# A change to a kernel

A Trainium2 kernel in raw Bass. Each change is traced through the code before it is run; then its result is given, and at the end why.

## The inputs

From the reference program:

~~~python
D_MODEL = 1024
BATCH = 1
SEQ = 256
DEPTH = 2
RMS_EPS = 1e-6
L2_EPS = 1e-6
NEG_INF = -1e30
DN_HEADS = 4
DN_HEAD_DIM = 128
DN_WIDTH = DN_HEADS * DN_HEAD_DIM
DN_CONV = 4
DN_CHUNK = 64
SC_GROUPS = 4
SC_WIDTH = SC_GROUPS * 128
SC_CONV = 3
SWA_Q_HEADS = 16
SWA_KV_HEADS = 2
SWA_HEAD_DIM = 64
SWA_WINDOW = 128
SWA_BLOCK = 128
FFN_DIM = 3584
N_EXPERTS = 8
TOP_K = 2
EXPERT_DIM = 3584
EVEN_IN_SIZES = (DN_WIDTH, DN_WIDTH, DN_WIDTH,
                 DN_WIDTH,
                 DN_HEADS, DN_HEADS,
                 SC_WIDTH, SC_WIDTH, SC_WIDTH)
EVEN_IN = sum(EVEN_IN_SIZES)
EVEN_MIX = DN_WIDTH + SC_WIDTH
ODD_IN_SIZES = (SWA_Q_HEADS * SWA_HEAD_DIM, SWA_KV_HEADS * SWA_HEAD_DIM, SWA_KV_HEADS * SWA_HEAD_DIM)
ODD_IN = sum(ODD_IN_SIZES)
ODD_MIX = SWA_Q_HEADS * SWA_HEAD_DIM
kernel_name = "hybrid_deltanet_shortconv_swa_moe"
_drawn_inputs = setup_inputs
def setup_inputs(seed: int = 0) -> dict:
    key = jax.random.key(seed)
    ks = iter(jax.random.split(key, 32))
    f32 = jnp.float32
    ne = (DEPTH + 1) // 2
    no = DEPTH // 2
    def dense(shape, fan_in):
        return jax.random.normal(next(ks), shape, f32) * (fan_in ** -0.5)
    def gain(shape):
        return 1.0 + 0.05 * jax.random.normal(next(ks), shape, f32)
    x = jax.random.normal(next(ks), (BATCH, SEQ, D_MODEL), f32)
    a_init = jax.random.uniform(next(ks), (ne, DN_HEADS), f32, 1.0, 16.0)
    dt = jnp.exp(jax.random.uniform(next(ks), (ne, DN_HEADS), f32,
                                    float(np.log(1e-3)), float(np.log(1e-1))))
    return {
        "x": x,
        "ev_norm1": gain((ne, D_MODEL)),
        "ev_w_in": dense((ne, D_MODEL, EVEN_IN), D_MODEL),
        "ev_conv_qkv": dense((ne, DN_CONV, 3 * DN_WIDTH), DN_CONV),
        "ev_a_log": jnp.log(a_init),
        "ev_dt_bias": dt + jnp.log(-jnp.expm1(-dt)),
        "ev_o_norm": gain((ne, DN_HEAD_DIM)),
        "ev_conv_sc": dense((ne, SC_CONV, SC_WIDTH), SC_CONV),
        "ev_w_out": dense((ne, EVEN_MIX, D_MODEL), EVEN_MIX),
        "ev_norm2": gain((ne, D_MODEL)),
        "ev_ffn_w1": dense((ne, D_MODEL, FFN_DIM), D_MODEL),
        "ev_ffn_w3": dense((ne, D_MODEL, FFN_DIM), D_MODEL),
        "ev_ffn_w2": dense((ne, FFN_DIM, D_MODEL), FFN_DIM),
        "od_norm1": gain((no, D_MODEL)),
        "od_w_in": dense((no, D_MODEL, ODD_IN), D_MODEL),
        "od_q_norm": gain((no, SWA_HEAD_DIM)),
        "od_k_norm": gain((no, SWA_HEAD_DIM)),
        "od_sinks": 0.5 * jax.random.normal(next(ks), (no, SWA_Q_HEADS), f32),
        "od_w_out": dense((no, ODD_MIX, D_MODEL), ODD_MIX),
        "od_norm2": gain((no, D_MODEL)),
        "od_router": dense((no, D_MODEL, N_EXPERTS), D_MODEL),
        "od_moe_w1": dense((no, N_EXPERTS, D_MODEL, EXPERT_DIM), D_MODEL),
        "od_moe_w3": dense((no, N_EXPERTS, D_MODEL, EXPERT_DIM), D_MODEL),
        "od_moe_w2": dense((no, N_EXPERTS, EXPERT_DIM, D_MODEL), EXPERT_DIM),
    }
def setup_inputs(seed=0):
    import zlib
    import numpy as np
    out = dict(_drawn_inputs(seed))
    spreads = {}
    factors = {'od_q_norm': 2.837, 'od_k_norm': 2.747, 'od_sinks': 16.594}
    for name, (base, spread) in spreads.items():
        noise = np.random.default_rng([zlib.crc32(name.encode()), seed]).standard_normal(out[name].shape)
        drawn = base * np.exp(spread * noise) if base else spread * noise
        out[name] = __import__('jax').numpy.asarray(drawn.astype(out[name].dtype))
    for name, factor in factors.items():
        out[name] = (out[name] * factor).astype(out[name].dtype)
    return out
~~~

## The kernel

This version passes the check below. Parts that the changes do not touch are left out, as marked.

~~~python
from contextlib import ExitStack
import numpy as np
import concourse.bass as bass
from concourse import mybir
F32 = mybir.dt.float32
F32R = mybir.dt.float32r
I32 = mybir.dt.int32
ALU = mybir.AluOpType
ACT = mybir.ActivationFunctionType
AX = mybir.AxisListType
P = 128
D = 1024
T = 256
TT = T // P
KD = D // P
H = 4
GW = 512
F = 3584
NF = F // GW
FC = GW // P
NE = 8
CAP = P
QH, KVH, HD = 16, 2, 64
GRP = QH // KVH
UNIT = KD * GW
HALF = UNIT // 2
NS = 3
EPS = 1e-6
NEG = -1e30
LEVELS = 7
U_Q, U_K, U_V, U_CG, U_XIN, U_BG, U_Z, U_OUT0, U_FFN = 0, 1, 2, 3, 4, 5, 6, 7, 9
U_IN1 = U_FFN + 3 * NF
U_OUT1 = U_IN1 + 3
U_ROUTER = U_OUT1 + 2
U_MOE = U_ROUTER + 1
U_PASS = 3 * NF * NE
# ... lines 37 to 59 left out
def build_program(nc, a, out):
    with ExitStack() as ctx:
# ... lines 62 to 102 left out
        Achunk = view(raw[0], TT * GW, TT, H, P)
        zs = ar(6180, H, T)
        ysc = ar(7204, H, T)
        cgx = ar(8228, H, 2 + T)
# ... lines 107 to 114 left out
        rr = sm(320, 2, TT, H)
# ... lines 116 to 139 left out
        convw, scw = sm(116, 3 * H, 4), sm(164, H, 3)
# ... lines 141 to 145 left out
        ps = [ctx.enter_context(nc.psum_tensor(f"ps{n}", [P, GW], F32)) for n in range(8)]
        H1, H3, TP, Y = ps[0:2], ps[2:4], ps[4:6], ps[6:8]
        def heads(t):
            return t[:, :].rearrange("p (h i) -> p h i", i=P)
        def pairs(t):
            return t[:, :].rearrange("p (k t) -> p k t", k=2)
        raw_full = sem("raw_full0 raw_full1 raw_full2")
        hi_ready, lo_ready, unit_used = sem("hi_ready lo_ready unit_used")
        dve_step, = sem("dve_step")
# ... lines 155 to 163 left out
            def link(ins):
                steps["dve"] += 1
                ins.then_inc(dve_step, 1)
                dve.wait_ge(dve_step, steps["dve"])
            return link
        def load(sp, u, s, dst, src):
            if not (isinstance(u, int) and u < NS):
                sp.wait_ge(lo_ready, 2 * (u - NS + 1))
            sp.dma_start(dst, src).then_inc(raw_full[s], 16)
        def split_hi(act, u, s, n, size=UNIT):
            act.wait_ge(raw_full[s], 16 * (n + 1))
            if not (isinstance(u, int) and u < NS):
                act.wait_ge(unit_used, u - NS + 1)
            for h in range(2):
                part = slice(h * size // 2, (h + 1) * size // 2)
                act.copy(whi[s][:, part], raw[s][:, part]).then_inc(hi_ready, 1)
        def split_lo(dve, u, s, size=UNIT, halves=(0, 1)):
            for h in halves:
                part = slice(h * size // 2, (h + 1) * size // 2)
                dve.wait_ge(hi_ready, 2 * u + h + 1)
                dve.tensor_tensor(wlo[s][:, part], raw[s][:, part], whi[s][:, part].bitcast(F32),
                                  ALU.subtract).then_inc(lo_ready, 1)
# ... lines 186 to 207 left out
        def act_norm(act, n, src, between=()):
# ... lines 209 to 211 left out
            act.activation(rs, ss, ACT.Sqrt).then_inc(n_rt, 1)
            for work in between:
                work()
            for b in range(4):
                act.wait_ge(hT_ps, 4 * n + b + 1)
                act.copy(hThi[:, 2 * b:2 * b + 2, :], pairs(ps[b])).then_inc(hThi_ready, 1)
        def dve_norm(dve, n, link, before=(), between=()):
# ... lines 219 to 221 left out
            dve.tensor_scalar(ss, ss, 1.0 / D, EPS, ALU.mult, ALU.add).then_inc(n_ms, 1)
# ... lines 223 to 267 left out
        def first_loads(sp, u0, w1, w3, order=(0, 1, 2)):
# ... lines 269 to 280 left out
        def act_silu(act, tiles, u, g):
            act.wait_ge(unit_used, u + 1)
# ... lines 283 to 286 left out
        def act_aT(act, g):
            act.wait_ge(aT_ps, g - 2 * NF + 1)
            act.copy(aThi[:, 0], heads(TP[0])).then_inc(aThi_ready, 1)
        def dve_gate(dve, tiles, u, g):
            dve.wait_ge(unit_used, u + 1)
# ... lines 292 to 294 left out
        def dve_aT(dve, g):
            dve.wait_ge(aThi_ready, g + 1)
            dve.tensor_tensor(aTlo[:, 0], heads(TP[0]), aThi[:, 0].bitcast(F32), ALU.subtract).then_inc(aTlo_ready, 1)
        def pe_up(pe, u, s, to):
            tokens_by_columns(pe, u, to[:, :], 0, s=s, left=(xghi, xglo)).then_inc(unit_used, 1)
        def pe_turn(pe, g):
            pe.wait_ge(a_ready, g + 1)
            for c in range(FC):
                ins = pe.transpose(TP[0][:, c * P:c * P + P], actf[:, 0, c * P:c * P + P], ident)
            ins.then_inc(aT_ps, 1)
# ... lines 305 to 321 left out
        PROJ = [ps[4:6], ps[6:8], ps[0:2]]
# ... lines 323 to 326 left out
        PAIR = [slice(0, 2), slice(2, 4)]
        NAT = [4, 5, 2, 3]
        BLOCKS = [(t, b) for t in range(TT) for b in range(2)]
        brow_taken, tap_ready = sem("brow_taken tap_ready")
        with nc.Block() as block:
            @block.sync
            def _(sp):
                sp.dma_start(xres[:, :, :], a["x"][0].rearrange("(t p) d -> p t d", p=P)).then_inc(x_in, 16)
                sp.dma_start(gain, a["ev_norm1"].to_broadcast([P, D])).then_inc(gain_in, 16)
                for u in range(U_FFN):
                    load(sp, u, u % NS, *even_unit(u))
                first_loads(sp, U_FFN, ffn_col(w1f), ffn_col(w3f), order=(1, 2, 0))
            @block.scalar
            def _(act):
# ... lines 341 to 351 left out
                def take(n, dst):
                    act.wait_ge(unit_used, n + 1)
                    for b in range(2):
                        act.copy(dst[:, PAIR[b], :], pairs(PROJ[BANKS[n]][b])).then_inc(proj_taken, 1)
# ... lines 356 to 361 left out
                for n in range(3):
                    take(n, conv_in[n][:, :, 3:3 + T])
                    act.wait_ge(proj_taken, 2 * n + 2)
# ... lines 365 to 368 left out
                take(3, cgx[:, :, 2:2 + T])
                hi_u(act, U_Z)
                for n, x in enumerate((Q, K)):
                    act.wait_ge(conv_done, n + 1)
                    act.activation(x, x, ACT.Silu).then_inc(silu_done, 1)
                for n, x in enumerate((Q, K)):
                    act.wait_ge(silu_done, n + 1)
# ... lines 376 to 388 stand in the diff
                act.wait_ge(unit_used, 7)
                for b in range(2):
                    act.activation(zs[:, PAIR[b], :], pairs(PROJ[2][b]), ACT.Silu).then_inc(proj_taken, 1)
                for t, b in BLOCKS:
                    act.wait_ge(tri_init, 2 * t + b + 1)
                    act.copy(Tm[t][:, PAIR[b]], heads(ps[4 + 2 * t + b])[:, PAIR[0]]).then_inc(T_ready, 1)
                for n in range(1, LEVELS):
                    for t, b in BLOCKS:
                        act.wait_ge(m1_ps, 4 * (n - 1) + 2 * t + b + 1)
                        act.copy(M1[t][:, PAIR[b]], heads(ps[2 * t + b])[:, PAIR[0]]).then_inc(m1_ready, 1)
                act.wait_ge(u_ps, 1)
                act.copy(Vn[:, 0], heads(ps[0])).then_inc(u_ready, 1)
                act.wait_ge(u_ps, 3)
                act.copy(wT, heads(ps[2])).then_inc(u_ready, 1)
                act.wait_ge(s1_ps, 1)
                act.copy(S1, heads(ps[3])).then_inc(s1_ready, 1)
                for t in range(TT):
# ... lines 406 to 408 left out
                    act.activation(om[:, t, :], om[:, t, :], ACT.Sqrt).then_inc(o_rt, 1)
                act.wait_ge(row_ps, 6)
                act.dma_start(xres[:, :, :], a["x"][0].rearrange("(t p) d -> p t d", p=P)).then_inc(x_again, 16)
                act.wait_ge(mix_ready, 2)
                for n, x in enumerate((Q, ysc)):
# ... lines 414 to 419 left out
            def _(dve):
# ... lines 421 to 423 left out
                dve.memset(cgx[:, :, 0:2], 0.0).then_inc(pads, 1)
# ... lines 425 to 445 left out
                for n in range(8, 0, -1):
                    link(dve.scalar_tensor_tensor(t6, t6, 1.0 / (2 * n + 1), t5, ALU.add, ALU.mult))
                link(dve.scalar_tensor_tensor(t6, t6, 1.0, t4, ALU.add, ALU.mult))
                link(dve.tensor_scalar(pre, pre, 0.0, None, ALU.max))
                link(dve.scalar_tensor_tensor(t6, t6, 2.0, pre, ALU.mult, ALU.add))
                link(dve.scalar_tensor_tensor(gdec, t6, -1.0, over_heads(alog, TT), ALU.mult, ALU.mult))
                link(dve.tensor_scalar(eb, eb, 1.0, None, ALU.add))
# ... lines 453 to 461 left out
                def conv(dst, src, w, taps):
                    if taps == 3:
                        for c in range(H):
                            dve.tensor_scalar(dst[:, c, :], src[:, c, 0:T], w[:, c, 0:1], None, ALU.mult).then_inc(dve_step, 1)
                        steps["dve"] += H
                        dve.wait_ge(dve_step, steps["dve"])
                    for j in range(1, taps):
                        for c in range(H):
                            ins = dve.scalar_tensor_tensor(dst[:, c, :], src[:, c, j:j + T], w[:, c, j:j + 1],
                                                           dst[:, c, :], ALU.mult, ALU.add)
                            if j < taps - 1:
                                ins.then_inc(dve_step, 1)
                        if j < taps - 1:
                            steps["dve"] += H
                            dve.wait_ge(dve_step, steps["dve"])
                    return ins
                for n, x in enumerate((Q, K, V)):
                    dve.wait_ge(tap_ready, H * n + H)
                    conv(x, conv_in[n], convw[:, H * n:H * n + H], 4).then_inc(conv_done, 1)
                    if n < 2:
                        lo_u(dve, U_XIN + n)
                dve.wait_ge(proj_taken, 8)
                dve.wait_ge(unit_used, 5)
                for b in range(2):
# ... lines 486 to 491 stand in the diff
                    link(dve.tensor_tensor(attnT[:, t], heads(ps[2 + t]), along(Gc[:, t, :], P), ALU.subtract))
# ... lines 493 to 509 stand in the diff
                link(dve.tensor_tensor(kd, kd, rk[:, 0, :], ALU.mult))
                link(dve.tensor_scalar(so, rq, float(P) ** -0.5, None, ALU.mult))
                link(dve.tensor_tensor(so2, so, so, ALU.mult))
                link(dve.tensor_scalar(so2, so2, 1.0 / P, None, ALU.mult))
                for t in range(TT):
# ... lines 515 to 527 stand in the diff
                    dve.tensor_tensor(dst, heads(ps[NAT[n]]), along(scale, P), ALU.mult).then_inc(nat_ready, 1)
                dve.wait_ge(brow_taken, 2)
                dve.wait_ge(lev_in, 16)
                def off(n, t, b):
                    return dve.tensor_tensor(Aoff[t][:, PAIR[b]], Achunk[:, t, PAIR[b]], over_heads(lev[:, n], 2),
                                             ALU.mult)
                for t in range(TT):
                    dve.wait_ge(kk_ps, 2 * t + 1)
                    link(dve.tensor_tensor(Achunk[:, t], heads(ps[NAT[2 * t]]), Achunk[:, t], ALU.mult))
                    for b in range(2):
                        link(off(0, t, b))
                        dve.tensor_tensor(Bm[t][:, PAIR[b]], over_heads(ident, 2), Aoff[t][:, PAIR[b]],
                                          ALU.subtract).then_inc(B_ready, 1)
                for t in range(TT):
                    dve.wait_ge(kk_ps, 2 * t + 2)
                    dve.tensor_tensor(attnT[:, t], heads(ps[NAT[2 * t + 1]]), attnT[:, t], ALU.mult).then_inc(kk_taken, 1)
# ... lines 544 to 546 left out
                dve.wait_ge(eG_ready, 1)
                dve.tensor_tensor(Q[:, :, P:T], Q[:, :, P:T], eG, ALU.mult).then_inc(qdec_ready, 1)
                for n in range(1, LEVELS):
# ... lines 550 to 553 left out
                    if 2 <= n <= 5:
                        u = U_OUT0 + n // 4
                        split_lo(dve, u, u % NS, halves=(n % 2,))
                    for t, b in BLOCKS:
                        j = 4 * (n - 1) + 2 * t + b
                        dve.wait_ge(upd_ps, j + 1)
                        if n < LEVELS - 1:
                            dve.wait_ge(T_ready, j + 1)
                            dve.tensor_tensor(Tm[t][:, PAIR[b]], Tm[t][:, PAIR[b]], heads(ps[4 + 2 * t + b])[:, PAIR[0]],
                                              ALU.subtract).then_inc(T_ready, 1)
                        dve.wait_ge(B_ready, j + 1)
                        dve.tensor_tensor(Bm[t][:, PAIR[b]], Bm[t][:, PAIR[b]], heads(ps[4 + 2 * t + b])[:, PAIR[1]],
                                          ALU.subtract).then_inc(B_ready, 1)
                dve.wait_ge(u_ps, 2)
                link(dve.tensor_copy(Vn[:, 1], heads(ps[1])))
                dve.wait_ge(ws_ps, 1)
                dve.tensor_tensor(Vn[:, 1], Vn[:, 1], heads(ps[5]), ALU.subtract).then_inc(vnew_ready, 1)
                dve.wait_ge(proj_taken, 14)
                for t in range(TT):
                    dve.wait_ge(o_ssq, t + 1)
                    link(dve.tensor_tensor(om[:, t, :], ps[7][:, t * H:t * H + H], so2[:, t, :], ALU.mult))
                    dve.tensor_scalar(om[:, t, :], om[:, t, :], EPS, None, ALU.add).then_inc(o_ms, 1)
                    x = Q[:, :, t * P:t * P + P]
                    link(dve.scalar_tensor_tensor(x, heads(O[t]), onorm, zs[:, :, t * P:t * P + P], ALU.mult, ALU.mult))
# ... lines 578 to 581 left out
                for t in range(TT):
                    dve.wait_ge(row_ps, 5 + t)
                    x = Q[:, :, t * P:t * P + P]
                    dve.tensor_tensor(x, x, heads(ps[t]), ALU.mult).then_inc(mix_ready, 1)
                for n, x in enumerate((Q, ysc)):
# ... lines 587 to 591 left out
                for n in range(4):
# ... lines 593 to 595 left out
                    dve.wait_ge((out_ps, unit_used)[t], (h + 1, U_OUT0 + h + 1)[t])
                    x = xres[:, t, h * GW:h * GW + GW]
                    dve.tensor_tensor(x, x, ps[n][:, :], ALU.add).then_inc(out_added, 1)
            @block.tensor
            def _(pe):
# ... lines 601 to 605 left out
                for k in range(KD):
                    ins = product(pe, ps[1][0:2 * H, 0:T], wh[:, k], wl[:, k], hThi[:, k, :], hTlo[:, k, :],
                                  k == 0, k == KD - 1)
                ins.then_inc(ab_done, 1)
# ... lines 610 to 616 stand in the diff
                        ch = slice(c * P, c * P + P)
                        to = pairs(PROJ[BANKS[n]][c // 2])[:, c % 2, :]
                        for k in range(KD):
                            ins = product(pe, to, wh[:, k, ch], wl[:, k, ch], hThi[:, k, :], hTlo[:, k, :],
                                          k == 0, k == KD - 1)
                    ins.then_inc(unit_used, 1)
                def rows(n0, bank):
                    for n in range(TT):
                        pe.wait_ge(row_ready, n0 + n + 1)
                        pe.matmul(ps[bank + n][:, :], ones, rowbuf[n].rearrange("p h i -> p (h i)"), start=True,
                                  stop=True).then_inc(row_ps, 1)
                project(0)
# ... lines 629 to 633 left out
                project(1)
# ... lines 635 to 638 left out
                for n in range(2, 5):
                    project(n)
                    if n == 3:
                        rows(0, 2)
# ... lines 643 to 645 left out
                        for h in range(H):
                            at = 64 + (n * TT + t) * H + h
                            ins = pe.matmul(ps[0][:, at:at + 1], sq[n][:, h, t * P:t * P + P], ones[:, 0:1],
                                            start=True, stop=True)
# ... lines 650 to 663 stand in the diff
                    tok = slice(t * P, t * P + P)
                    for h in range(H):
# ... lines 666 to 673 stand in the diff
                    for h in range(2):
                        ins = pe.transpose(heads(ps[4 + 2 * t + b])[:, h, :], Bm[t][:, 2 * b + h], ident)
                    ins.then_inc(tri_init, 1)
                pe.wait_ge(proj_taken, 14)
                for n in range(1, LEVELS):
                    for t, b in BLOCKS:
# ... lines 680 to 682 left out
                        for h in range(2):
                            ins = pe.matmul(heads(ps[2 * t + b])[:, h, :], Aoff[t][:, 2 * b + h], Tm[t][:, 2 * b + h],
                                            start=True, stop=True)
                        ins.then_inc(m1_ps, 1)
                    for t, b in BLOCKS:
# ... lines 688 to 690 left out
                        if n < LEVELS - 1:
                            for h in range(2):
                                pe.matmul(heads(ps[4 + 2 * t + b])[:, h, :], Bm[t][:, 2 * b + h], M1[t][:, 2 * b + h],
                                          start=True, stop=True)
                        for h in range(2):
                            ins = pe.matmul(heads(ps[4 + 2 * t + b])[:, 2 + h, :], M1[t][:, 2 * b + h], Bm[t][:, 2 * b + h],
                                            start=True, stop=True)
                        ins.then_inc(upd_ps, 1)
                for t in range(TT):
                    pe.wait_ge(B_ready, 4 * (LEVELS - 1) + 2 * t + 2)
                    for h in range(H):
                        ins = pe.matmul(heads(ps[t])[:, h, :], Bm[t][:, h], Vn[:, t, h], start=True, stop=True)
                    ins.then_inc(u_ps, 1)
                for h in range(H):
                    ins = pe.matmul(heads(ps[2])[:, h, :], KN[:, 1, h], Bm[1][:, h], start=True, stop=True)
                ins.then_inc(u_ps, 1)
                pe.wait_ge(u_ready, 1)
                for h in range(H):
                    ins = pe.matmul(heads(ps[3])[:, h, :], KN[:, 0, h], Vn[:, 0, h], start=True, stop=True)
                ins.then_inc(s1_ps, 1)
                for h in range(H):
                    ins = pe.matmul(heads(O[0])[:, h, :], Vn[:, 0, h], attnT[:, 0, h], start=True, stop=True)
# ... lines 713 to 715 left out
                for h in range(H):
                    ins = pe.matmul(heads(ps[5])[:, h, :], wT[:, h], S1[:, h], start=True, stop=True)
# ... lines 718 to 732 left out
                for h in range(2):
                    u = U_OUT0 + h
                    for t in range(TT):
                        ins = tokens_by_columns(pe, u, ps[2 * h + t][:, :], t)
                        ins.then_inc((out_ps, unit_used)[t], 1)
        with nc.Block() as block:
# ... lines 739 to 751 left out
            def _(act):
                act_norm(act, 1, (out_added, 4))
                act_silu(act, TT, u0, 0)
                def round_gated(i):
                    act.wait_ge(unit_used, u0 + 3 * i + 2)
# ... lines 757 to 759 left out
                with act.Fori(1, NF) as i:
                    w1, w3, w2 = unit_of(i)
# ... lines 762 to 774 left out
            def _(dve):
                link = linker(dve)
                dve_norm(dve, 1, link)
                def add_y(i, part):
                    for n in part:
# ... lines 780 to 782 left out
                        else:
                            dve.wait_ge(unit_used, down_unit(i) + 1)
# ... lines 785 to 787 left out
                        dve.tensor_tensor(x, x, Y4[n][:, :], ALU.add).then_inc(y_added, 1)
# ... lines 789 to 799 left out
                def step(i, last):
                    w1, w3, w2 = unit_of(i)
                    split_lo(dve, w3, 0)
                    split_gated(i - 1)
                    split_lo(dve, w2, 1)
                    split_lo(dve, w1 + 3, 2)
                    gate(i, w3)
                    if last:
                        split_gated(i)
                    add_y(i - 1, range(4))
# ... lines 810 to 820 left out
            def _(pe):
                pe_norm(pe, 1)
                def up(u, s, to, fresh=None):
# ... lines 824 to 833 left out
                    ins.then_inc(unit_used, 1)
                def down_step(i, s):
# ... lines 836 to 839 left out
                    for n in range(4):
# ... lines 841 to 847 left out
                        ins.then_inc(y_done if n < 3 else unit_used, 1)
                up(u0, 0, H1, fresh=1)
                up(u0 + 1, 1, H3)
                def step(i):
                    w1, w3, w2 = unit_of(i)
                    pe.wait_ge(sil_ready, 2 * i)
                    up(w1, 2, H1)
                    pe.wait_ge(a_ready, 2 * i)
                    up(w3, 0, H3)
                    down_step(i - 1, 1)
# ... lines 858 to 872 left out
        with nc.Block() as block:
# ... lines 874 to 879 left out
            def _(act):
# ... lines 881 to 883 left out
                def take_turned(b):
                    act.wait_ge(qT_ps, b + 2)
                    act.copy(qT[:, 2 * b:2 * b + 2, :], pairs(ps[QBANK[b]])).then_inc(qT_ready, 1)
                for c, (col, n, hs) in enumerate(GROUPS):
                    for t in range(TT):
                        if t == 0:
                            act.wait_ge(qkv_ps, c + 1)
                        else:
                            act.wait_ge(unit_used, U_IN1 + c + 1)
# ... lines 893 to 900 left out
                    act.activation(hrs[:, :, hs], hss[:, :, hs], ACT.Sqrt).then_inc(h_rt, 1)
# ... lines 902 to 920 left out
                for b in range(4):
                    act.wait_ge(aoT_ps, b + 1)
                    act.copy(hThi[:, 2 * b:2 * b + 2, :], pairs(ps[b])).then_inc(aoT_hi, 1)
# ... lines 924 to 927 left out
            def _(dve):
# ... lines 929 to 931 left out
                for c, (col, n, hs) in enumerate(GROUPS):
                    if c == 1:
                        dve.wait_ge(qT_ps, 1)
                        dve.tensor_copy(kT, pairs(ps[6])).then_inc(kT_ready, 1)
                    for t in range(TT):
                        dve.wait_ge(h_sq, TT * c + t + 1)
                        dve.tensor_reduce(hss[:, t, hs], hsq[:, t, hs], AX.X, ALU.add).then_inc(dve_step, 1)
                    steps["dve"] += TT
                    dve.wait_ge(dve_step, steps["dve"])
                    dve.tensor_scalar(hss[:, :, hs], hss[:, :, hs], 1.0 / HD, EPS, ALU.mult, ALU.add).then_inc(h_ms, 1)
# ... lines 942 to 1012 left out
                for n in range(4):
# ... lines 1014 to 1016 left out
                    dve.wait_ge((out_ps, unit_used)[t], (3 + h, U_OUT1 + h + 1)[t])
                    x = xres[:, t, h * GW:h * GW + GW]
                    dve.tensor_tensor(x, x, ps[4 + n][:, :], ALU.add).then_inc(out_added, 1)
            @block.tensor
            def _(pe):
# ... lines 1022 to 1028 left out
                for c, (col, n, hs) in enumerate(GROUPS):
                    for t in range(TT):
                        ins = tokens_by_columns(pe, U_IN1 + c, ps[2 * c + t][:, 0:n], t, n=n, fresh=None if c else 2)
                        ins.then_inc((qkv_ps, unit_used)[t], 1)
# ... lines 1033 to 1044 left out
                def scores(j):
# ... lines 1046 to 1048 left out
                    for h in range(4):
                        hh = 4 * g + h
                        rows = slice(HD * (hh % 2), HD * (hh % 2) + HD)
# ... lines 1052 to 1095 left out
                for h in range(2):
                    for t in range(TT):
                        ins = tokens_by_columns(pe, U_OUT1 + h, ps[4 + 2 * h + t][:, :], t)
                        ins.then_inc((out_ps, unit_used)[t], 1)
# ... lines 1100 to 1112 left out
        with nc.Block() as block:
# ... lines 1114 to 1121 left out
            def tiles(q, e, i):
                return G0 + NF * NE * q + NF * e + i
            @block.sync
            def _(sp):
                def moe_loads(q):
                    def step(e, i, w1):
                        _, u, _ = units(q, e, i)
                        load(sp, u, 0, band(raw[0], KD, GW), moe_col(w3m, e)(i))
                        load(sp, u + 1, 1, band(raw[1], FC, D), moe_down(e)(i - 1))
                        if w1 is not None:
                            load(sp, u + 2, 2, band(raw[2], KD, GW), w1)
# ... lines 1133 to 1161 left out
            def _(act):
# ... lines 1163 to 1165 left out
                def gathered(n):
                    act.wait_ge(xg_ps, n + 1)
                    for b in range(2):
                        act.copy(xghi[:, 4 * b:4 * b + 4, :], heads(GATHER[b])).then_inc(xghi_ready, 1)
                def expert_out(q, e):
                    act.wait_ge(unit_used, down_unit(q, e) + 1)
                    for h in range(2):
                        act.copy(yhi[:, 4 * h:4 * h + 4, :], heads(Y[h])).then_inc(yhi_ready, 1)
                def step(q, e, i, before_w3=None, before_aT=None, split_w1=True):
                    n0 = uses(q, e)
                    w1, w3, w2 = units(q, e, i)
                    if split_w1:
                        split_hi(act, w1, 2, n0 + i - 1)
                    if before_w3:
                        before_w3()
                    split_hi(act, w3, 0, n0 + i)
                    if before_aT:
                        before_aT()
                    act_aT(act, tiles(q, e, i - 1))
                    split_hi(act, w2, 1, n0 + i)
                    act_silu(act, 1, w1, tiles(q, e, i))
                def next_input(q, e):
                    act.wait_ge(unit_used, units(q, e, NF - 1)[1] + 1)
                    gathered(NE * q + e + 1)
                def expert(q, e):
                    first = isinstance(e, int) and e == 0
# ... lines 1192 to 1215 left out
            def _(dve):
# ... lines 1217 to 1221 left out
                dve.wait_ge(unit_used, U_ROUTER + 1)
# ... lines 1223 to 1248 left out
                link(dve.tensor_tensor(gates[:, :, 0:NE], gate, tmp, ALU.add))
# ... lines 1250 to 1252 left out
                link(dve.scalar_tensor_tensor(tmp, rank, 1.0, chosen, ALU.add, ALU.mult))
                link(dve.tensor_scalar(slot_of[:, :, 0:NE], tmp, -1.0, None, ALU.add))
                link(dve.tensor_reduce(cnt[:, 0:1], ps[6][:, 32:32 + NE], AX.X, ALU.max))
                dve.tensor_scalar(flag[0:1, 0:1], cnt[0:1, 0:1], float(CAP), None, ALU.is_gt).then_inc(flag_ready, 1)
                def select(q, e, n):
# ... lines 1258 to 1261 left out
                    for t in range(TT):
                        dve.tensor_scalar(slots_of(t), iota, float(CAP * q), rcol[:, t:t + 1], ALU.add,
# ... lines 1264 to 1267 left out
                def gathered(n):
                    for b in range(2):
                        dve.wait_ge(xghi_ready, 2 * n + b + 1)
                        dve.tensor_tensor(xglo[:, 4 * b:4 * b + 4, :], heads(GATHER[b]),
# ... lines 1272 to 1275 left out
                def expert_out(n):
                    for h in range(2):
                        dve.wait_ge(yhi_ready, 2 * n + h + 1)
                        dve.tensor_tensor(ylo[:, 4 * h:4 * h + 4, :], heads(Y[h]),
                                          yhi[:, 4 * h:4 * h + 4, :].bitcast(F32), ALU.subtract).then_inc(ylo_ready, 1)
                def scattered(e, n, part):
                    if part[0] == 0:
                        dve.tensor_copy(gcol, gates[:, :, bass.ds(e, 1)].rearrange("p t n -> p (t n)")).then_inc(gcol_ready, 1)
                        dve.wait_ge(gcol_ready, n + 1)
                    for j in part:
                        t, h = divmod(j, 2)
                        dve.wait_ge(sc_done, 4 * n + j + 1)
                        x = xres[:, t, h * GW:h * GW + GW]
                        dve.scalar_tensor_tensor(x, SCATTER[j][:, :], gcol[:, t:t + 1], x, ALU.mult,
# ... lines 1290 to 1298 stand in the diff
                    split_lo(dve, w2, 1)
                    split_lo(dve, w2 + 1, 2)
                    if scat:
                        scat((0, 1))
                    dve_gate(dve, 1, w3, tiles(q, e, i))
                    if scat:
                        scat((2, 3))
                    if after_gate:
                        after_gate()
                def expert(q, e):
                    n = NE * q + e
                    first, last = (isinstance(e, int) and e == x for x in (0, NE - 1))
                    def slots():
# ... lines 1312 to 1318 stand in the diff
                    step(q, e, NF - 1, after_gate=None if last else lambda: gathered(n + 1))
                    if not last:
                        step(q, e, NF)
                def moe(q):
                    n0 = NE * q
                    if q:
                        dve.wait_ge(out_sent, 16)
                    select(q, 0, n0)
# ... lines 1327 to 1332 stand in the diff
                        expert(q, e)
                    expert(q, NE - 1)
                    dve_aT(dve, tiles(q, NE, -1))
                    expert_out(n0 + NE - 1)
# ... lines 1337 to 1344 left out
            def _(pe):
                pe_norm(pe, 3)
                s = U_ROUTER % NS
# ... lines 1348 to 1354 left out
                ins.then_inc(unit_used, 1)
# ... lines 1356 to 1367 left out
                def gather(n):
                    pe.wait_ge(sel_ready, 2 * n + 2)
                    for k in range(KD):
                        for t in range(TT):
                            ins = pe.matmul(heads(GATHER[k // 4])[:, k % 4, :], xn[:, t, k * P:k * P + P],
# ... lines 1373 to 1378 left out
                def down_product(g, u, s, first, last):
                    pe.wait_ge(aTlo_ready, g + 1)
                    pe.wait_ge(lo_ready, 2 * u + 2)
                    for h in range(2):
                        ins = down(pe, Y[h][:, :], s, h, first, last)
                    ins.then_inc(unit_used, 1)
                def scatter(n, part):
                    if part[0] == 0:
                        pe.wait_ge(ylo_ready, 2 * n + 2)
                        pe.wait_ge(PT_ready, n + 1)
                    for j in part:
                        t, h = divmod(j, 2)
                        if j >= 2:
                            pe.wait_ge(sc_added, 4 * n + j - 1)
# ... lines 1393 to 1402 stand in the diff
                    if gath:
                        gath()
                    down_product(tiles(q, e, i - 1), w2, 1, start, stop)
                    if scat:
                        scat((2, 3))
                    pe_turn(pe, tiles(q, e, i))
# ... lines 1409 to 1415 stand in the diff
                        step(q, e, i)
                    if not last:
                        pe.wait_ge(xglo_ready, 2 * n + 4)
                        step(q, e, NF, stop=True)
                def moe(q):
                    n0 = NE * q
                    u = U_MOE + U_PASS * q
                    gather(n0)
# ... lines 1424 to 1430 stand in the diff
                    expert(q, NE - 1)
                    down_product(tiles(q, NE, -1), down_unit(q, NE - 1), 2, False, True)
                    scatter(n0 + NE - 1, (0, 1, 2, 3))
                moe(0)
# ... lines 1435 to 1462 left out
~~~

## The check

Each version is built for the chip and then run in the instruction-level simulator with its race detector on. The run must end, and the outputs must be finite and agree with the reference within bounds. A version can fail by a data race, a semaphore race, a deadlock, NaN or inf, wrong values, a read of memory that it has not written, or a refusal by the build. The simulator fills memory that was never written with NaN and refuses most reads of bytes that still belong to an earlier tile.

## Change 1, to the kernel above

~~~diff
--- before.py
+++ after.py
@@ -376,13 +376,13 @@
                     act.activation(sq[n], x, ACT.Square).then_inc(l2_sq, 1)
                 act.wait_ge(conv_done, 3)
                 act.activation(V, V, ACT.Silu).then_inc(silu_done, 1)
+                act.wait_ge(l2_ms, 1)
+                act.activation(rr, rr, ACT.Sqrt).then_inc(l2_rt, 1)
                 for t in range(TT):
                     act.wait_ge(diff_ready, t + 1)
                     act.activation(attnT[:, t], attnT[:, t], ACT.Exp).then_inc(dec_exp, 1)
                 act.activation(kd, kd, ACT.Exp).then_inc(dec_exp, 1)
                 act.activation(kg, Gc[:, 1, :], ACT.Exp).then_inc(dec_exp, 1)
-                act.wait_ge(l2_ms, 1)
-                act.activation(rr, rr, ACT.Sqrt).then_inc(l2_rt, 1)
                 act.activation(eG, heads(ps[3]), ACT.Exp).then_inc(eG_ready, 1)
                 for u in (U_OUT0, U_OUT0 + 1):
                     hi_u(act, u)
@@ -486,6 +486,9 @@
                     x = cgx[:, PAIR[b], 2:2 + T]
                     dve.tensor_tensor(x, x, pairs(PROJ[0][b]), ALU.mult).then_inc(proj_taken, 1)
                 lo_u(dve, U_Z)
+                dve.wait_ge(l2_ps, 1)
+                dve.tensor_scalar(rr, ps[0][:, 64:64 + 4 * H].rearrange("p (a t h) -> p a t h", a=2, t=TT), EPS, None,
+                                  ALU.add).then_inc(l2_ms, 1)
                 dve.wait_ge(lo_ready, 2 * U_Z + 2)
                 for t in range(TT):
                     dve.wait_ge(row_ps, t + 1)
@@ -493,17 +496,18 @@
                     if t == 0:
                         link(dve.tensor_tensor(kd, heads(ps[2])[:, :, P - 1], Gc[:, 0, :], ALU.subtract))
                     dve.tensor_scalar(attnT[:, t], attnT[:, t], 0.0, None, ALU.min).then_inc(diff_ready, 1)
-                dve.wait_ge(l2_ps, 1)
-                dve.tensor_scalar(rr, ps[0][:, 64:64 + 4 * H].rearrange("p (a t h) -> p a t h", a=2, t=TT), EPS, None,
-                                  ALU.add).then_inc(l2_ms, 1)
-                dve.wait_ge(proj_taken, 10)
-                link(conv(ysc, cgx, scw, 3))
                 dve.wait_ge(l2_rt, 1)
                 link(dve.reciprocal(rr, rr))
                 rq, rk = rr[:, 0], rr[:, 1]
                 link(dve.tensor_tensor(bk, beta, rk, ALU.mult))
                 for t in range(TT):
                     row(t, bk[:, t, :], ident)
+                dve.wait_ge(proj_taken, 10)
+                link(conv(ysc, cgx, scw, 3))
+                dve.wait_ge(unit_used, 6)
+                for b in range(2):
+                    x = ysc[:, PAIR[b], :]
+                    dve.tensor_tensor(x, x, pairs(PROJ[1][b]), ALU.mult).then_inc(proj_taken, 1)
                 dve.wait_ge(dec_exp, 4)
                 link(dve.tensor_tensor(kg, kg, beta[:, 1, :], ALU.mult))
                 link(dve.tensor_tensor(kg, kg, rk[:, 1, :], ALU.mult))
@@ -515,13 +519,9 @@
                     link(dve.tensor_tensor(attnT[:, t], attnT[:, t], over_heads(upper), ALU.mult))
                     link(dve.tensor_tensor(attnT[:, t], attnT[:, t], along(rk[:, t, :], P), ALU.mult))
                     link(dve.tensor_tensor(Achunk[:, t], attnT[:, t], over_heads(strict), ALU.mult))
-                dve.wait_ge(unit_used, 6)
-                for b in range(2):
-                    x = ysc[:, PAIR[b], :]
-                    dve.tensor_tensor(x, x, pairs(PROJ[1][b]), ALU.mult).then_inc(proj_taken, 1)
                 for t in range(TT):
                     dve.wait_ge(row_ps, 3 + t)
-                    dve.tensor_tensor(Achunk[:, t], heads(ps[t]), Achunk[:, t], ALU.mult).then_inc(brow_taken, 1)
+                    dve.tensor_tensor(Achunk[:, t], heads(ps[6 + t]), Achunk[:, t], ALU.mult).then_inc(brow_taken, 1)
                 for n, (dst, scale) in enumerate(((KN[:, 0], kd), (KN[:, 1], kg), (Vn[:, 0], beta[:, 0, :]),
                                                   (Vn[:, 1], beta[:, 1, :]))):
                     dve.wait_ge(nat_ps, n + 1)
@@ -610,7 +610,7 @@
                 def project(n):
                     u = n
                     if n >= 2:
-                        pe.wait_ge(proj_taken, 2 * (n - 1) if n < U_Z else 2 * n)
+                        pe.wait_ge(proj_taken, 2 * (n - 1))
                     wh, wl = band(whi[u % NS], KD, GW), band(wlo[u % NS], KD, GW)
                     pe.wait_ge(lo_ready, 2 * u + 2)
                     for c in range(H):
@@ -650,14 +650,18 @@
                 ins.then_inc(l2_ps, 1)
                 project(5)
                 pe.wait_ge(proj_taken, 10)
-                pe.wait_ge(eG_ready, 1)
                 pe.wait_ge(silu_done, 3)
                 for n in range(4):
+                    if n >= 2:
+                        pe.wait_ge((diff_ready, eG_ready)[n - 2], (2, 1)[n - 2])
                     t = n % 2
                     for h in range(H):
                         ins = pe.transpose(heads(ps[NAT[n]])[:, h, :], (K, V)[n // 2][:, h, t * P:t * P + P], ident)
                     ins.then_inc(nat_ps, 1)
-                rows(2, 0)
+                pe.wait_ge(proj_taken, 12)
+                rows(2, 6)
+                pe.wait_ge(l2_ms, 1)
+                project(6)
                 for n in range(4):
                     pe.wait_ge(nat_ready, n + 1)
                     t = n // 2
@@ -666,8 +670,6 @@
                         ins = pe.matmul(heads(ps[NAT[n]])[:, h, :], K[:, h, tok], (K, Q)[n % 2][:, h, tok],
                                         start=True, stop=True)
                     ins.then_inc(kk_ps, 1)
-                pe.wait_ge(brow_taken, 2)
-                project(6)
                 pe.wait_ge(kk_taken, 2)
                 for t, b in BLOCKS:
                     pe.wait_ge(B_ready, 2 * t + b + 1)
@@ -1290,9 +1292,10 @@
                                                  ALU.add).then_inc(sc_added, 1)
                     if part[-1] == 3:
                         dve.wait_ge(sc_added, 4 * n + 4)
-                def step(q, e, i, first=None, scat=None, after_gate=None):
+                def step(q, e, i, split_w3=True, first=None, scat=None, after_gate=None):
                     w1, w3, w2 = units(q, e, i)
-                    split_lo(dve, w3, 0)
+                    if split_w3:
+                        split_lo(dve, w3, 0)
                     if first:
                         first()
                     dve_aT(dve, tiles(q, e, i - 1))
@@ -1312,7 +1315,7 @@
                         turned(n)
                         if not last:
                             select(q, e + 1, n + 1)
-                    step(q, e, 1, first=None if first else lambda: expert_out(n - 1),
+                    step(q, e, 1, split_w3=not first, first=None if first else lambda: expert_out(n - 1),
                          scat=None if first else lambda part: scattered(e - 1, n - 1, part), after_gate=slots)
                     with dve.Fori(2, NF - 1) as i:
                         step(q, e, i)
@@ -1327,6 +1330,7 @@
                     for n in range(NS) if q else (2,):
                         split_lo(dve, U_MOE + U_PASS * q + n, n)
                     gathered(n0)
+                    split_lo(dve, U_MOE + U_PASS * q + NS, 0)
                     dve_gate(dve, 1, U_MOE + U_PASS * q + 1, tiles(q, 0, 0))
                     expert(q, 0)
                     with dve.Fori(1, NE - 1) as e:
@@ -1393,10 +1397,12 @@
                         to = SCATTER[j][:, :]
                         pe.matmul(to, PT[:, t, :], yhi[:, 4 * h:4 * h + 4, :], start=True, stop=False)
                         pe.matmul(to, PT[:, t, :], ylo[:, 4 * h:4 * h + 4, :], start=False, stop=True).then_inc(sc_done, 1)
-                def step(q, e, i, scat=None, gath=None, start=False, stop=False):
+                def step(q, e, i, scat=None, gath=None, start=False, stop=False, turn_last=False):
                     w1, w3, w2 = units(q, e, i)
                     pe.wait_ge(sil_ready, tiles(q, e, i))
                     pe_up(pe, w1, 2, H1[0])
+                    if turn_last:
+                        pe_turn(pe, tiles(q, e, i - 1))
                     if scat:
                         scat((0, 1))
                     pe_up(pe, w3, 0, H3[0])
@@ -1409,7 +1415,8 @@
                 def expert(q, e):
                     n = NE * q + e
                     first, last = (isinstance(e, int) and e == x for x in (0, NE - 1))
-                    step(q, e, 1, scat=None if first else lambda part: scatter(n - 1, part), start=True)
+                    step(q, e, 1, scat=None if first else lambda part: scatter(n - 1, part), start=True,
+                         turn_last=first)
                     turn_slots(n)
                     step(q, e, 2, gath=None if last else lambda: gather(n + 1))
                     with pe.Fori(3, NF) as i:
@@ -1424,7 +1431,6 @@
                     pe.wait_ge(xglo_ready, 2 * n0 + 2)
                     pe_up(pe, u, 0, H1[0])
                     pe_up(pe, u + 1, 1, H3[0])
-                    pe_turn(pe, tiles(q, 0, 0))
                     expert(q, 0)
                     with pe.Fori(1, NE - 1) as e:
                         expert(q, e)
~~~

### Trace

1. Hunks in order.
 - ACT: the `l2_ms` wait and `rr` Sqrt (`l2_rt`) move before the attnT Exps.
 - DVE: the `rr` read of `ps[0]` (`l2_ms`) moves before the differences.
 - DVE: `row(t, bk…)` moves before `conv(ysc…)`. The `ysc` product with `PROJ[1]` (`proj_taken` 11, 12) moves up. The brow read goes from `ps[t]` to `ps[6 + t]`.
 - PE: `project(6)` waits `proj_taken` 10 instead of 12. The transposes split their wait. `rows(2, 6)` replaces `rows(2, 0)`, with a wait for 12. `project(6)` moves before the kk products and waits `l2_ms`.
 - MoE DVE: the w3 low split of expert 0, step 1 moves before the first gate.
 - MoE PE: the turn of tile 0 moves behind `pe_up(pe, w1, 2, H1[0])`.

2. ACT and DVE with the moved l2 part. DVE reaches `wait_ge(l2_ps, 1)` after `lo_u(dve, U_Z)`. PE produces `l2_ps` before `project(5)`, from the squares that ACT made earlier. ACT then waits `l2_ms` before the Exps. Could the chain ACT → DVE → PE close on itself? PE needs nothing from the differences before `l2_ps`. `lo_u(U_Z)` needs ACT's `hi_u(act, U_Z)`, issued before the Silus, and the split waits only for `unit_used` 4. No cycle. If attnT shares memory with `sq`, the new wait precedes its write, so the order is stronger than before.

3. Does `rr` stay ordered? DVE writes, `l2_ms`; ACT Sqrt in place, `l2_rt`; DVE waits, then `link(dve.reciprocal(rr, rr))`. Every reader of `rk` follows. `ps[0]` is read by DVE after `l2_ps`, and PE's next write into it is `project(6)` behind `pe.wait_ge(l2_ms, 1)`. Closed.

4. Is rowbuf free when `row(t, bk…)` comes earlier? PE reads it in `rows(0, 2)`, and DVE waited `row_ps` 1 and 2 in the difference loop before reaching the rows. Might rowbuf share memory with ysc or cgx? The passing order had a live ysc across the row writes. cgx was already being filled around the first rows. The view definition of rowbuf is left out, but an overlap with ysc would have broken the old order.

5. Moved `ysc` product. `link(conv(ysc, cgx, scw, 3))` waits the last tap. `wait_ge(unit_used, 6)` means units 0 to 5 are used, so banks 6 and 7 hold unit 5. The `proj_taken` ledger runs: takes 0 to 2 give 6, take 3 gives 8, cgx 10, ysc 12, zs 14. ACT's last pair waits `unit_used` 7, which needs `project(6)`, which PE issues after 12. The two engines' increments stay ordered, so no threshold can be met by the wrong ones.

6. Transposes, NAT = [4, 5, 2, 3].
 - n=0, 1 write banks 4 and 5, freed by `proj_taken` 10, with K final at `silu_done` 3.
 - n=2 writes bank 2 after `diff_ready` 2. Both bank 2 reads, the t=0 difference and the kd read of column P − 1, are linked before `diff_ready` 1.
 - n=3 writes bank 3 after `eG_ready` 1. Its DVE reader finished before `diff_ready` 2, which ACT awaited before Exp, so both readers are done.
 The Trainium skill's PSUM page makes any two engines in one bank and quadrant a collision. Here ACT may read bank 3 while PE writes bank 2, which are different banks.

7. `rows(2, 6)` writes banks 6 and 7 after `proj_taken` 12, when the DVE reads are complete. It raises `row_ps` to 3 and 4; DVE waits `3 + t` and reads `ps[6 + t]`. The indices agree. Next writers of these banks are the tri_init transposes, `ps[4 + 2*t + b]`, t=1. They wait `B_ready` 3 and 4, and DVE raises `B_ready` only after `dve.wait_ge(brow_taken, 2)`. Closed.

8. Deadlock around `proj_taken` 12: DVE's ysc product needs `l2_rt`, `proj_taken` 10 and `unit_used` 6. PE has finished `project(5)` and waits only for diff, eG, then 12. DVE does not wait on `nat_ps` or `row_ps` 3 before giving 12. Progress holds.

9. `project(6)` early. Low split: `lo_ready` 14 is reached before the DVE differences. Banks 0 and 1: no printed later DVE or ACT read of their old contents exists except the `rr` read. zs is written sooner, while attnT, KN, Vn and Achunk are being formed. Those live beyond zs's write in the old order too, so they cannot share its place. V is read last by transposes that precede `project(6)` on PE, whose matmuls complete in order by the tensor page of the Trainium skill. m1 writes into banks 0 to 3 wait `proj_taken` 14 and follow `kk_taken` 2. Banks 4 and 5 for tri_init have been read by then as well.

10. MoE DVE. With base u = U_MOE + U_PASS·q, units u, u+1, u+2 use slots 0, 1, 2, and `units(q, 0, 1)[1]` is u+3 in slot 0. The moved split names `U_MOE + U_PASS * q + NS`, that is u+3, slot 0, and `split_w3=not first` removes exactly one copy, so it runs once. `wlo[0]` was read by `pe_up(pe, u, 0, …)`. DVE waits `hi_ready` for u+3, and ACT's `split_hi` waits `unit_used` u+1 first. The overwrite is ordered. The order of low splits, u+2, u+3, u+4, stays ascending.

11. Can that split block the gate for ever? Gate 0 now follows hi(u+3). ACT reaches it after silu of tile 0, which needs `pe_up(u)`. The load of u+3 needs lo(u), already done. In ACT's `step`, `split_hi(w3)` precedes `act_aT`, so it needs no turn. ACT's `expert` body, with what it passes as `before_w3`, is left out. PE waits `sil_ready`, runs w1 = u+2, whose halves are both ready, and only then needs `a_ready` for the turn. No cycle on the printed lines.

12. MoE PE. `turn_last=first` is true only for static e=0. Tile `tiles(q, 0, 0)` is turned once, before `pe_up(pe, w3, 0, H3[0])`, and the turn's wait on `a_ready` protects the DVE gate's read of H3. H1[0] is rewritten by w1 after `sil_ready` says tile 0's read is over. ACT's silu of tile 1 comes after `act_aT` of tile 0, hence after the turn has read actf. Middle experts get their tile 0 from step NF of the one before; expert 7 likewise.

13. No fault was met. The riskiest new access is the write of banks 6 and 7 by `rows(2, 6)`, closed by `pe.wait_ge(proj_taken, 12)`; next is `project(6)` over `ps[0]`, closed by the `l2_ms` wait. The remaining risk lies in the left-out aliases and in ACT's `expert`. The forecast is a pass.

Verdict before the run: it passes the check (chance of passing: 87 in 100).

### Result

The version passed the check.

## Why change 1 passed

A near version failed with a data race:

~~~text
PsumBankConflict: PSUM bank conflict (core 0): PE WRITE(ps2) and the earlier DVE READ(ps2) both use PSUM bank 2, partitions 0-31, and nothing orders them: the earlier instruction is DVE instruction #95 and engine PE is only synchronized with DVE instructions through #90.
Prior Instruction I-435 : DVE TensorTensor wait:S[dve_step]>=48 out=[dt.float32@small_set+96:[[480, 128], [1, 4]]] in=[dt.float32@ps2_set+127:[[512, 128], [128, 4]], dt.float32@small_set+40:[[480, 128], [1, 4]]] op=AluOpType.subtract  update:S[dve_step]++1
[cut]
~~~

From that version to this one (the hunks that bear on the fault; 7 others are left out):

~~~diff
--- before.py
+++ after.py
@@ -653,13 +653,14 @@
                 pe.wait_ge(silu_done, 3)
                 for n in range(4):
-                    if n == 3:
-                        pe.wait_ge(eG_ready, 1)
+                    if n >= 2:
+                        pe.wait_ge((diff_ready, eG_ready)[n - 2], (2, 1)[n - 2])
                     t = n % 2
                     for h in range(H):
                         ins = pe.transpose(heads(ps[NAT[n]])[:, h, :], (K, V)[n // 2][:, h, t * P:t * P + P], ident)
                     ins.then_inc(nat_ps, 1)
+                pe.wait_ge(proj_taken, 12)
+                rows(2, 6)
                 pe.wait_ge(l2_ms, 1)
                 project(6)
-                rows(2, 6)
                 for n in range(4):
                     pe.wait_ge(nat_ready, n + 1)
~~~

The easiest place to break is the K/V transposes reusing banks 2 and 3, since `NAT = [4, 5, 2, 3]`. The old `pe.wait_ge(eG_ready, 1)` stood before all four transposes. ACT gives `eG_ready` only after both differences, so it covered bank 2 as well.

The change splits that wait. Transpose 2 writes `ps[2]` only after `diff_ready` 2. DVE's t=0 difference and the linked `kd` read of `heads(ps[2])[:, :, P - 1]` both finish before `diff_ready` 1. Transpose 3 writes `ps[3]` after `eG_ready` 1. ACT's last read of it is then done, and ACT had itself awaited `diff_ready` 2.

The near version kept only `if n == 3: pe.wait_ge(eG_ready, 1)`, leaving transpose 2 without a wait on the differences. Its message pairs PE WRITE(ps2) with a DVE read of `ps2` at offset 127, step 128, count 4, subtract: the `kd` line, #95, while PE knew DVE only through #90. The writer is likely the n=2 transpose, as the PE instruction is cut.

The rule is in the message and in the Trainium skill's PSUM page: two engines in one bank and quadrant must be ordered. The page says the chip raises `PSUM_COLLISION` without stalling.

The trace in hindsight. The forecast was right. Step 6 decided it: `diff_ready` 2 for bank 2 and `eG_ready` 1 for bank 3. Step 2 is false in "the split waits only for `unit_used` 4": `split_hi` first waits `raw_full[s]`, and the load behind it waits `lo_ready` 8; neither closes a cycle. Step 8 is false in "waits only for diff, eG, then 12": after `project(5)` PE also waits `proj_taken` 10 and `silu_done` 3, which DVE and ACT give before the differences and the Exps, so neither closes a cycle. Step 4 guessed about `rowbuf`, whose view is left out: `cgx` is now read after the new row writes, which the old order did not do. Step 9 left out `K`, now read by the kk products after `project(6)`; its place against `zs` is not printed. Step 11 rests partly on ACT's left-out `expert`. The pass settles these three doubts for the simulator run only.

To carry over. When one wait in front of a loop is split by iteration or moved into it, list for each iteration the PSUM bank it writes and the last read of that bank on each other engine, small single-column reads included, and find the increment that covers it.
